# A change to a kernel

A Trainium2 kernel in raw Bass. Each change is traced through the code before it is run; then its result is given, and at the end why.

## The inputs

From the reference program:

~~~python
D_MODEL = 1024
BATCH = 1
SEQ = 256
DEPTH = 2
DEC_BATCH = 8
DEC_SEQ = 1
PAST_LEN = 2048
PAGE_SIZE = 128
N_META = 16
NH_M = 4
DH_M = 128
W_M = NH_M * DH_M
MLSTM_CHUNK = 128
C_CONV = 512
CONV_W = 31
H_A = 8
KV_A = 2
DH_A = 64
ROT_DIM = DH_A // 4
ROPE_THETA = 500000.0
WINDOW = 128
ATTN_BLOCK = WINDOW
D_FF = 2816
FFN_CONV_W = 3
IN_SIZES = (W_M, W_M, W_M, NH_M, NH_M, W_M, C_CONV, C_CONV, H_A * DH_A, KV_A * DH_A, KV_A * DH_A, 3 * D_MODEL)
IN_COLS = sum(IN_SIZES)
RMS_EPS = 1e-6
LN_EPS = 1e-5
kernel_name = "hybrid_mlstm_conformer_swa_step"
_drawn_inputs = setup_inputs
def setup_inputs(seed: int = 0) -> dict:
    key = jax.random.key(seed)
    ks = list(jax.random.split(key, 40))
    def nrm(shape, scale):
        return scale * jax.random.normal(ks.pop(), shape, jnp.float32)
    wb = min(WINDOW, PAST_LEN)
    d = {}
    d['x_prompt'] = nrm((BATCH, SEQ, D_MODEL), 1.0)
    d['x_sample'] = nrm((DEC_BATCH, DEC_SEQ, D_MODEL), 1.0)
    d['state_mlstm_c'] = nrm((DEPTH, DEC_BATCH, NH_M, DH_M, DH_M), 0.05)
    d['state_mlstm_n'] = nrm((DEPTH, DEC_BATCH, NH_M, DH_M), 0.1)
    d['state_mlstm_m'] = nrm((DEPTH, DEC_BATCH, NH_M), 1.0)
    d['state_conv'] = nrm((DEPTH, DEC_BATCH, CONV_W - 1, C_CONV), 0.5)
    d['cache_swa_k'] = nrm((DEPTH, DEC_BATCH, wb, KV_A, DH_A), 1.0)
    d['cache_swa_v'] = nrm((DEPTH, DEC_BATCH, wb, KV_A, DH_A), 1.0)
    d['state_ffn_conv'] = nrm((DEPTH, DEC_BATCH, FFN_CONV_W - 1, D_FF), 1.0)
    d['meta_tokens'] = nrm((N_META, D_MODEL), 1.0)
    d['norm1_g'] = 1.0 + nrm((DEPTH, D_MODEL), 0.02)
    d['w_in'] = nrm((DEPTH, D_MODEL, IN_COLS), D_MODEL ** -0.5)
    d['b_igate'] = nrm((DEPTH, NH_M), 0.1)
    d['b_fgate'] = 3.0 + nrm((DEPTH, NH_M), 0.5)
    d['w_mlstm_out'] = nrm((DEPTH, W_M, D_MODEL), W_M ** -0.5)
    d['w_dconv'] = nrm((DEPTH, CONV_W, C_CONV), CONV_W ** -0.5)
    d['b_dconv'] = nrm((DEPTH, C_CONV), 0.02)
    d['ln_conv_g'] = 1.0 + nrm((DEPTH, C_CONV), 0.02)
    d['ln_conv_b'] = nrm((DEPTH, C_CONV), 0.02)
    d['w_conv_out'] = nrm((DEPTH, C_CONV, D_MODEL), C_CONV ** -0.5)
    d['attn_sinks'] = nrm((DEPTH, H_A), 0.5)
    d['w_attn_out'] = nrm((DEPTH, H_A * DH_A, D_MODEL), (H_A * DH_A) ** -0.5)
    d['b_merge'] = nrm((DEPTH, 3 * D_MODEL), 0.02)
    d['w_out'] = nrm((DEPTH, D_MODEL, D_MODEL), D_MODEL ** -0.5)
    d['norm2_g'] = 1.0 + nrm((DEPTH, D_MODEL), 0.02)
    d['w_ffn_gate'] = nrm((DEPTH, D_MODEL, D_FF), D_MODEL ** -0.5)
    d['w_ffn_up'] = nrm((DEPTH, D_MODEL, D_FF), D_MODEL ** -0.5)
    d['w_ffn_conv'] = nrm((DEPTH, FFN_CONV_W, D_FF), FFN_CONV_W ** -0.5)
    d['b_ffn_conv'] = nrm((DEPTH, D_FF), 0.02)
    d['w_ffn_down'] = nrm((DEPTH, D_FF, D_MODEL), D_FF ** -0.5)
    d['final_norm_g'] = 1.0 + nrm((D_MODEL,), 0.02)
    return d
def setup_inputs(seed=0):
    import zlib
    import numpy as np
    out = dict(_drawn_inputs(seed))
    spreads = {}
    factors = {'attn_sinks': 5.553, 'b_merge': 3.838, 'final_norm_g': 2.797}
    for name, (base, spread) in spreads.items():
        noise = np.random.default_rng([zlib.crc32(name.encode()), seed]).standard_normal(out[name].shape)
        drawn = base * np.exp(spread * noise) if base else spread * noise
        out[name] = __import__('jax').numpy.asarray(drawn.astype(out[name].dtype))
    for name, factor in factors.items():
        out[name] = (out[name] * factor).astype(out[name].dtype)
    return out
~~~

## The kernel

This version passes the check below. Parts that the changes do not touch are left out, as marked.

~~~python
from contextlib import ExitStack
import numpy as np
import concourse.bass as bass
from concourse import mybir
F32 = mybir.dt.float32
F32R = mybir.dt.float32r
ALU = mybir.AluOpType
ACT = mybir.ActivationFunctionType
AX = mybir.AxisListType
P = 128
D_MODEL = 1024
SEQ = 256
DEPTH = 2
NS = 8
PAST_LEN = 2048
N_META = 16
NH_M = 4
# ... lines 18 to 33 left out
NP = N_META + SEQ
T = NP + NS
KD = D_MODEL // P
KC = C_CONV // P
KF = D_FF // P
BLOCKS = [(0, 128), (128, 128), (256, 16)]
# ... lines 40 to 45 left out
GLU_B = GLU_A + C_CONV
Q_A = GLU_B + C_CONV
# ... lines 48 to 54 stand in the diff
for _name, _w in CONST_WIDTHS:
    CONST_AT[_name] = (_at, _at + _w)
# ... lines 57 to 70 left out
def constants():
    c = np.zeros((P, CONST_COLS), np.float32)
    def part(name):
        a, b = CONST_AT[name]
        return c[:, a:b]
# ... lines 76 to 81 left out
    part("cos")[:] = 1.0
    for head in range(2):
        base = head * DH_A
        part("cos")[base:base + half] = np.cos(ang)
        part("cos")[base + half:base + ROT_DIM] = np.cos(ang)
        part("sin")[base:base + half] = -np.sin(ang)
        part("sin")[base + half:base + ROT_DIM] = np.sin(ang)
        for i in range(half):
            part("rot")[base + i, base + half + i] = 1.0
            part("rot")[base + half + i, base + i] = 1.0
    q = np.arange(P)[:, None]
    k = np.arange(P)[None, :]
    part("amask")[:, :P] = np.where(k >= q, 0.0, -MASKED)
# ... lines 95 to 101 stand in the diff
        g, jb = divmod(r, R_A * NS)
        part("half")[r, g * DH_A:(g + 1) * DH_A] = 1.0
        part("eye32")[r, jb] = 1.0
    for b in range(NS):
        part("eye32")[2 * R_A * NS + b, b] = 1.0
# ... lines 107 to 157 left out
RAW_THROUGH = []
for _n in range(N_PIECES):
# ... lines 160 to 165 stand in the diff
TAPS_AT = [BUSY.get(n, 4) if CONV_FROM <= n < CONV_TO else 0 for n in range(N_PIECES)]
assert sum(TAPS_AT) >= KC * CONV_W
# ... lines 168 to 192 left out
Y_BLOCKS = [(N_META, P), (N_META + P, P), (NP, NS)]
def program(nc, ins, outs):
# ... lines 195 to 198 left out
    with ExitStack() as ctx:
        def sb(name, shape, dt=F32):
            return ctx.enter_context(nc.sbuf_tensor(name, shape, dt))
        w_at = (nc.sbuf_base + 31) // 32 * 32
        w_raw = [sb(f"w_raw{i}", [P, 1024]) for i in range(SLOTS)]
        w_lo = [nc.alloc_sbuf_tensor_at(f"w_lo{i}", [P, 1024], F32R, offset=w_at + 4096 * i) for i in range(SLOTS)]
        w_hi = [sb(f"w_hi{i}", [P, 1024], F32R) for i in range(SLOTS)]
        x = sb("x", [P, KD, T])
# ... lines 207 to 218 stand in the diff
        sb("arena", [P, arena_floats])
        def at(name, shape, offset_floats, dt=F32):
            size = int(np.prod(shape[1:]))
            assert offset_floats + size <= arena_floats, (name, offset_floats, size)
            zone[name] = (offset_floats, offset_floats + size)
            return nc.alloc_sbuf_tensor_at(name, shape, dt, offset=arena_at + 4 * offset_floats)
        TK = KC * T
# ... lines 226 to 232 left out
        conv_lo = at("conv_lo", [P, KC, T], o + TK, F32R)
        sig_b = at("sig_b", [P, KC, T], o)
        conv_total = at("conv_total", [P, 2, T], o)
        conv_sq = at("conv_sq", [P, KC, T], o + TK)
        o += 2 * TK
        merged = at("merged", [P, KD, T], o)
        x_squares = at("x_squares", [P, KD, T], o)
        u_pad = at("u_pad", [P, KC, HIST + NP], o)
# ... lines 241 to 246 stand in the diff
        ffn_end = o
        act_hi = at("act_hi", [P, KF, T], 0, F32R)
# ... lines 249 to 252 left out
        qa_t = at("qa_t", [P, R_A, T], o); o += TK
# ... lines 254 to 256 left out
        att_hi = at("att_hi", [P, R_A, T], o, F32R); o += TK
        cache_v_rows = at("cache_v_rows", [P, NS, P], o); o += NS * P
        key_t = at("key_t", [P, NS, P], o)
        att_lo = at("att_lo", [P, R_A, T], o, F32R); o += TK
# ... lines 261 to 275 left out
        kv_rows = at("kv_rows", [P, 4 * P], zone["probs_t"][0])
        o = zone["va_rows"][0]
# ... lines 278 to 285 left out
        conv_raw = at("conv_raw", [120, NS, P], o); o += TK
        qm_t = at("qm_t", [P, NH_M, T], o); o += TK
        vm_t = at("vm_t", [P, NH_M, T], o)
        num_all = at("num_all", [P, NH_M, T], o); o += TK
        o_sig = at("o_sig", [P, NH_M, T], o); o += TK
# ... lines 291 to 297 stand in the diff
        a_row = at("a_row", [4, NP], o + T + NP)
        wt_row = at("wt_row", [4, NP], o + T + 2 * NP); o += TK
# ... lines 300 to 306 left out
        assert o <= zone["cache_k_rows"][0]
        n_rows = at("n_rows", [36, P], zone["km_rows"][0])
        conv_std = at("conv_std", [P, 2, T], zone["km_rows"][0] + P)
        o = zone["o_sig"][0]
# ... lines 311 to 331 left out
        work = [ctx.enter_context(nc.psum_tensor(f"work{i}", [P, 512], F32)) for i in range(5)]
        tile_banks = ps_tile + work[2:5]
        def con(name, rows=P):
            a, b = CONST_AT[name]
            return const[0:rows, a:b]
# ... lines 337 to 340 left out
        def sem(name, per_layer, before=0):
            s = ctx.enter_context(nc.semaphore(name))
            counts[name] = (per_layer, before)
            return s
        def value(name, l, k):
            per_layer, before = counts[name]
            return l * per_layer + before + k
# ... lines 348 to 354 left out
        conv_in = sem("conv_in", 16)
        keys_in = sem("keys_in", 16)
# ... lines 357 to 362 stand in the diff
        stored = sem("stored", 16 * STORES)
        y_stored = sem("y_stored", 0, 64)
# ... lines 365 to 382 left out
        dw_spread = sem("dw_spread", 1)
# ... lines 384 to 400 left out
        hist_ready = sem("hist_ready", 3)
        keys_ready = sem("keys_ready", 2)
# ... lines 403 to 408 stand in the diff
        unit_exp = sem("unit_exp", 30)
        pt_ready = sem("pt_ready", PT_THROUGH[-1])
# ... lines 411 to 418 left out
        masks_ready = sem("masks_ready", 0)
# ... lines 420 to 439 left out
        tap_done = sem("tap_done", KC * CONV_W)
        hist_sum = sem("hist_sum", 5)
# ... lines 442 to 447 stand in the diff
        s_out = sem("s_out", 2)
        s_lo = sem("s_lo", 1)
# ... lines 450 to 480 left out
        ident, ones = con("ident"), con("ones")
        def units_of(u):
            blk, pair = UNITS[u]
            q0, nq = BLOCKS[blk]
            k0 = max(0, q0 - WINDOW)
            nk = q0 + nq - k0
            return blk, pair, q0, nq, k0, nk
# ... lines 488 to 494 stand in the diff
            whole = slot[:, 0:nk * ncol].rearrange("p (k n) -> p k n", k=nk)
            if kind in W_COLS:
# ... lines 497 to 511 left out
            if kind == "down":
                rows = w_ffn_down[l, k0 * P:(k0 + nk) * P, i * ncol:(i + 1) * ncol]
# ... lines 514 to 517 left out
        def _(sp):
# ... lines 519 to 524 left out
            for l in range(DEPTH):
# ... lines 526 to 528 left out
                def load_vectors():
# ... lines 530 to 544 left out
                    sp.dma_start(ffn_raw[:, 0:2, :], hist[0:2 * P].rearrange("(i p) c -> p i c", p=P)).then_inc(ffn_in, 16)
                    sp.dma_start(ffn_raw[0:NS * 2 * KF - 2 * P, 2, :], hist[2 * P:NS * 2 * KF]).then_inc(ffn_in, 16)
                def load_states():
# ... lines 548 to 551 left out
                    with nc.allow_non_contiguous_dma(reason="a few words"):
# ... lines 553 to 555 left out
                        sp.dma_start(sink_b, attn_sinks[l].rearrange("(a h) -> a h", a=1).to_broadcast([P, H_A])).then_inc(tiny_in, 16)
                        sp.dma_start(sink_s, attn_sinks[l].rearrange("(h a c) -> h a c", a=1, c=1)
                                     .to_broadcast([H_A, NS, 1])).then_inc(tiny_in, 16)
# ... lines 559 to 580 left out
                def store_kv():
                    sp.wait_ge(kv_ready, value("kv_ready", l, 1))
                    sp.dma_start(p_k[l, 0].rearrange("t g d -> t (g d)"), kv_rows[:, 0:P]).then_inc(kv_stored, 16)
# ... lines 584 to 589 stand in the diff
                        sp.dma_start(p_m[l].rearrange("a h -> h a"), m_row[:, NP - 1:NP]).then_inc(stored, 16)
                        sp.dma_start(s_m[l].rearrange("b h -> h b"), m_row[:, NP:T]).then_inc(stored, 16)
# ... lines 592 to 605 left out
                def stores_done():
                    sp.wait_ge(conv_stored, value("conv_stored", l, 32))
                    sp.wait_ge(c_stored[0], value("c_stored0", l, 32))
                    sp.wait_ge(c_stored[1], value("c_stored1", l, 32))
# ... lines 610 to 615 stand in the diff
                         90: [shift_windows], 132: [store_ffn], N_PIECES - 2: [stores_done]}
                for n in range(N_PIECES):
# ... lines 618 to 624 left out
            for half in range(2):
                cols = slice(half * 512, (half + 1) * 512)
# ... lines 627 to 632 left out
        def _(pe):
            mm, turn = nc.tensor.matmul, nc.tensor.transpose
# ... lines 635 to 653 left out
            for l in range(DEPTH):
                def turn_norm():
                    pe.wait_ge(norm_in, value("norm_in", l, 16))
                    mm(work[1][:, 0:KD], vec_raw[0:KD, 0, :], ident[0:KD, 0:KD], start=True, stop=True).then_inc(vec_turned, 1)
# ... lines 658 to 751 left out
                def rotate():
# ... lines 753 to 755 left out
                    for i, bank in enumerate((0, 3, 4, 1, 2)):
# ... lines 757 to 759 left out
                        mm(work[bank][:, 0:T], con("rot"), src, start=True, stop=True).then_inc(rotated, 1)
                def move_f():
                    pe.wait_ge(took_dve, value("took_dve", l, DVE_NO["if", 0] + 1))
                    pe.wait_ge(rope_sin, value("rope_sin", l, 1))
                    mm(work[0][0:64, 0:T], con("sel_f", 8), if_rows[:, :], start=True, stop=True).then_inc(f_moved, 1)
                def turn_kv():
# ... lines 766 to 770 left out
                    turn(work[3][0:NS, 3 * P:4 * P], va_t[:, NP:T], ident).then_inc(kv_turned, 1)
# ... lines 772 to 785 left out
                def turn_sample_scores():
                    pe.wait_ge(s_keys_ready, value("s_keys_ready", l, 1))
                    mm(work[2][0:64, 0:P], s_keys[:, :], ident, start=True, stop=True).then_inc(s_turned, 1)
                def turn_sample_probs():
                    pe.wait_ge(s_self, value("s_self", l, 1))
                    mm(work[1][:, P:P + 64], s_rows[:, 0:P], ident[0:64, 0:64], start=True, stop=True)
                    mm(work[1][:, P + 64:P + 96], con("half", 64), p_self[:, :], start=True, stop=True).then_inc(s_turned, 1)
# ... lines 793 to 801 left out
                def score_unit(u):
                    blk, pair, q0, nq, k0, nk = units_of(u)
                    if u == 0:
                        pe.wait_ge(s_out, value("s_out", l, 2))
                        pe.wait_ge(row_step, value("row_step", l, 1))
# ... lines 807 to 812 left out
                def turn_probs(u):
                    blk, pair, q0, nq, k0, nk = units_of(u)
# ... lines 815 to 827 left out
                def values_unit(u):
                    blk, pair, q0, nq, k0, nk = units_of(u)
# ... lines 830 to 832 left out
                    elif pair == 0:
                        pe.wait_ge(att_lo_ready, value("att_lo_ready", l, blk))
# ... lines 835 to 842 left out
                def turn_ml(i):
                    t0, n = BLOCKS[i]
# ... lines 845 to 853 left out
                    for h in range(NH_M):
                        turn(work[bk][0:n, h * P:(h + 1) * P], km_t[:, h, t0:t0 + n], ident)
                    for h in range(NH_M):
                        m = turn(work[bv][0:n, h * P:(h + 1) * P], vm_t[:, h, t0:t0 + n], ident)
                    m.then_inc(ml_turned, 1)
                def turn_a_wt():
                    pe.wait_ge(dw_ready, value("dw_ready", l, 2))
                    pe.wait_ge(att_lo_ready, value("att_lo_ready", l, 3))
                    for i, (t0, n) in enumerate(BLOCKS):
# ... lines 863 to 872 stand in the diff
                    pe.wait_ge(ml_rows_ready, value("ml_rows_ready", l, 2))
                    pe.wait_ge(v_padded, value("v_padded", l, 1))
                    for h in range(NH_M):
                        turn(work[2][0:STACK, h * P:(h + 1) * P], dk_pad[:, h, :, :].rearrange("p r b -> p (r b)")[:, 0:STACK], ident)
                    for h in range(NH_M):
                        m = turn(work[3][0:STACK, h * P:(h + 1) * P], v_pad[:, h, :, :].rearrange("p r b -> p (r b)")[:, 0:STACK], ident)
                    m.then_inc(sk_turned, 1)
                def outer(i):
# ... lines 881 to 886 left out
                    mm(work[3][:, 0:512], dk_stack[:, h * P:(h + 1) * P],
                       vd[:, 4 * half:4 * half + 4, :].rearrange("p b v -> p (b v)"), start=True, stop=True).then_inc(outer_done, 1)
                def nums_sample(h):
# ... lines 890 to 892 left out
                    for b in range(NS):
                        m = mm(work[4][:, T + h * NS + b:T + h * NS + b + 1], c_head[h % 2][:, b, :], qm_t[:, h, NP + b:NP + b + 1],
                               start=True, stop=True)
                    m.then_inc(nums_done, 1)
                def score_ml(h):
                    if h == 0:
                        pe.wait_ge(km_rows_ready, value("km_rows_ready", l, 3))
# ... lines 900 to 911 stand in the diff
                def nums_prompt(h):
                    pe.wait_ge(ml_p_ready, value("ml_p_ready", l, 2 * h + 2))
# ... lines 914 to 920 left out
                    v = [vm_rows[0:ns, blk, h, 0:P] for blk, ns, _, _, _ in SOURCES]
                    v_one = [vm_rows[0:ns, blk, h, :] for blk, ns, _, _, _ in SOURCES]
                    k = [km_rows[0:ns, blk, h * P:(h + 1) * P] for blk, ns, _, _, _ in SOURCES]
                    for blk, ns, t0, nt, c in SOURCES:
                        mm(work[2][:, t0:NP], v[blk], decay_d[0:ns, c:c + nt], start=(blk == 0), stop=(blk == 2))
                    for blk, ns, t0, nt, c in SOURCES:
                        m = mm(work[2][:, NP:NP + P + 1], k[blk], v_one[blk], start=(blk == 0), stop=(blk == 2),
                               skip_group_check=True)
                    m.then_inc(num_done, 1)
                    rows = slice(32 * h, 32 * h + 32)
# ... lines 931 to 934 left out
                def sum_conv():
                    pe.wait_ge(ml_p_ready, value("ml_p_ready", l, 8))
                    pe.wait_ge(conv_added, value("conv_added", l, 3))
                    mm(work[0][:, 0:T], ones[:, 0:P], conv_total[:, 0, :], start=True, stop=True).then_inc(ln_summed, 1)
                def sum_conv_squares():
                    pe.wait_ge(conv_added, value("conv_added", l, 6))
                    pe.wait_ge(dots_inv, value("dots_inv", l, 1))
                    mm(work[1][:, 0:T], ones[:, 0:P], conv_total[:, 1, :], start=True, stop=True).then_inc(ln_summed, 1)
                def spread_m():
                    pe.wait_ge(ml_p_ready, value("ml_p_ready", l, 8))
                    pe.wait_ge(dw_ready, value("dw_ready", l, 3))
                    mm(work[1][:, 0:T], con("sel32", 4), if_rows[0:4, :], start=True, stop=True).then_inc(m_spread, 1)
                def turn_n():
                    pe.wait_ge(n_kept, value("n_kept", l, 4))
                    pe.wait_ge(c_new, value("c_new", l, 8))
                    mm(work[3][0:36, 0:P], n_all, ident, start=True, stop=True).then_inc(n_turned, 1)
# ... lines 951 to 1029 left out
            for j in range(6):
                half, i = divmod(j, 3)
                t0, n = Y_BLOCKS[i]
# ... lines 1033 to 1046 left out
        def _(act):
            go = nc.scalar.activation
            def root_mean(w_sum, n, eps, src, dst, signal):
                act.wait_ge(*w_sum)
                go(dst, src, ACT.Sqrt, bias=eps, scale=1.0 / n).then_inc(signal, 1)
# ... lines 1052 to 1055 left out
            go(mask_r[:, 0:P], ident, ACT.Copy).then_inc(masks_ready, 1)
# ... lines 1057 to 1060 left out
            for l in range(DEPTH):
                def split_hi(n):
                    act.wait_ge(raw_in[n % SLOTS], value(f"raw_in{n % SLOTS}", l, RAW_THROUGH[n]))
                    r, h, _ = split_views(n, 0, PIECES[n][2])
                    go(h, r, ACT.Copy).then_inc(w_hi_ready, 1)
                def first_norm():
                    root_mean((squares_summed, value("squares_summed", l, 0)), D_MODEL, RMS_EPS, work[0][:, 0:T], rms[:, :], rms_ready)
                    act.wait_ge(vec_turned, value("vec_turned", l, 1))
                    go(vec[:, 0:KD], work[1][:, 0:KD], ACT.Copy).then_inc(vec_ready, 1)
                    split_hi(2)
                    for c in range(KD):
                        act.wait_ge(h_ready, value("h_ready", l, c + 1))
                        go(h_hi[:, c, :], h_full[:, c, :], ACT.Copy).then_inc(h_hi_ready, 1)
                def second_norm_hi(c):
                    f = first_token(l, "out")
                    act.wait_ge(took_dve, value("took_dve", l, DVE_NO["out", c] + 1))
                    go(xg_hi[:, c, f:T], x[:, c, f:T], ACT.Copy, scale=vcol("norm2", c)).then_inc(h_hi_ready, 1)
                def take(tile):
                    kind, t = tile
                    f = first_token(l, kind)
                    if kind == "gate":
# ... lines 1082 to 1084 left out
                        go(last_gates[:, :, t], gate_raw[:, t % 2, T - 10:T], ACT.Copy).then_inc(last_gate_kept, 1)
                        go(gate_buf[:, t % 4, f:T], gate_raw[:, t % 2, f:T], ACT.Identity, bias=vcol("b_ffn", t),
                           scale=vcol("w_ffn", 2 * KF + t)).then_inc(gate_first, 1)
# ... lines 1088 to 1111 left out
                def take_vectors():
                    act.wait_ge(vec_turned, value("vec_turned", l, 2))
                    go(vec[:, KD:VEC_COLS], work[1][:, KD:VEC_COLS], ACT.Copy).then_inc(vec_ready, 1)
                    act.wait_ge(vec_turned, value("vec_turned", l, 3))
                    go(ffn_hist[:, :], work[2][:, 0:NS * 2 * KF], ACT.Copy).then_inc(vec_ready, 1)
                def take_history():
                    for half in range(2):
                        act.wait_ge(conv_turned, value("conv_turned", l, half + 1))
                        go(u_hist[:, 4 * half:4 * half + 4, :, :].rearrange("p b t c -> p (b t c)"), work[3 + half][:, 0:480],
                           ACT.Copy).then_inc(hist_ready, 1)
                def take_conv_rows():
                    act.wait_ge(conv_turned, value("conv_turned", l, 3))
                    go(conv_rows[:, :], work[0][0:HIST, :], ACT.Copy)
                    go(conv_rows_s[:, :], work[3][0:NS, :], ACT.Copy).then_inc(hist_ready, 1)
# ... lines 1126 to 1130 left out
                def take_kv():
                    act.wait_ge(kv_turned, value("kv_turned", l, 1))
                    go(kv_rows[:, 0:2 * P], work[3][:, 0:2 * P], ACT.Copy)
                    go(kv_rows[0:NS, 2 * P:4 * P], work[3][0:NS, 2 * P:4 * P], ACT.Copy).then_inc(kv_ready, 1)
                    act.wait_ge(kv_turned, value("kv_turned", l, 2))
                    go(va_rows[:, 0:2, :].rearrange("p i d -> p (i d)"), work[4][:, 0:2 * P], ACT.Copy)
                    go(va_rows[0:N_META, 2, :], work[4][0:N_META, 2 * P:3 * P], ACT.Copy).then_inc(kv_ready, 1)
                def log_forget():
# ... lines 1139 to 1141 left out
                    go(lf_row[:, :], lf_row[:, :], ACT.Exp, scale=-1.0).then_inc(log_step, 1)
# ... lines 1143 to 1145 left out
                def weights_ml():
                    act.wait_ge(row_step, value("row_step", l, 10))
# ... lines 1148 to 1153 stand in the diff
                    go(s_keys[:, 32:64], work[2][:, P:P + 32], ACT.Copy).then_inc(s_keys_ready, 1)
                def exp_sample():
# ... lines 1156 to 1159 left out
                def take_sample_probs():
                    act.wait_ge(s_turned, value("s_turned", l, 2))
                    go(p_keys[:, :], work[1][:, P:P + 64], ACT.Copy).then_inc(s_p_ready, 1)
                def sample_att_hi():
                    act.wait_ge(s_out, value("s_out", l, 2))
                    go(att_hi[:, :, NP:T], att_s[:, :, :], ACT.Copy).then_inc(att_hi_ready, 1)
                def exp_unit(u):
                    blk, pair, q0, nq, k0, nk = units_of(u)
# ... lines 1168 to 1175 left out
                def take_probs(u):
                    blk, pair, q0, nq, k0, nk = units_of(u)
# ... lines 1178 to 1182 left out
                    for i, (c, n) in enumerate(key_chunks(nk)):
                        go(probs_t[0:n, u % 2, i * 512:i * 512 + R_A * nq], work[2 + i][0:n, 0:R_A * nq], ACT.Copy).then_inc(pt_ready, 1)
                def block_att_hi(blk):
                    q0, nq = BLOCKS[blk]
                    act.wait_ge(pv_done, value("pv_done", l, 4 * blk + 4))
# ... lines 1188 to 1194 left out
                def take_sample_ml():
                    act.wait_ge(sk_turned, value("sk_turned", l, 1))
                    go(dk_stack[:, :], work[2][0:STACK, :], ACT.Copy).then_inc(sk_rows_ready, 1)
                    go(v_stack[:, :], work[3][0:STACK, :], ACT.Copy).then_inc(sk_rows_ready, 1)
# ... lines 1199 to 1206 left out
                def take_nums(h):
                    act.wait_ge(num_done, value("num_done", l, h + 1))
                    go(num_all[:, h, 0:NP], work[2][:, 0:NP], ACT.Copy).then_inc(num_ready, 1)
                    go(c_prompt[:, h, :], work[2][:, NP:NP + P], ACT.Copy).then_inc(c_prompt_ready, 1)
                    go(n_all[:, 32 + h:33 + h], work[2][:, NP + P:NP + P + 1], ACT.Copy).then_inc(n_kept, 1)
# ... lines 1212 to 1214 left out
                def silu_conv():
# ... lines 1216 to 1218 left out
                    for c in range(KC):
                        act.wait_ge(conv_silu, value("conv_silu", l, c + 1))
                        go(conv_hi[:, c, :], uc[:, c, :], ACT.Copy).then_inc(conv_hi_ready, 1)
                def sample_nums():
                    act.wait_ge(nums_done, value("nums_done", l, 4))
                    go(num_all[:, :, NP:T], work[4][:, T:T + 32].rearrange("p (h b) -> p h b", h=NH_M), ACT.Copy).then_inc(num_ready, 1)
# ... lines 1225 to 1228 left out
                def take_n():
                    act.wait_ge(n_turned, value("n_turned", l, 1))
                    go(n_rows[:, :], work[3][0:36, 0:P], ACT.Copy).then_inc(n_ready, 1)
                def ml_his():
                    for h in range(NH_M):
                        act.wait_ge(hm_ready, value("hm_ready", l, h + 1))
                        go(ml_hi[:, h, :], num_all[:, h, :], ACT.Copy).then_inc(ml_hi_ready, 1)
                def merged_his(n):
                    for kind, t in PIECES[n][4]:
                        act.wait_ge(merged_ready, value("merged_ready", l, KD + t + 1))
                        f = first_token(l, kind)
                        go(h_hi[:, t, f:T], merged[:, t, f:T], ACT.Copy).then_inc(merged_hi_ready, 1)
# ... lines 1241 to 1245 left out
                def act_his(n):
                    for kind, t in PIECES[n][4]:
                        f = first_token(l, kind)
                        act.wait_ge(took_dve, value("took_dve", l, DVE_NO["up", t] + 1))
                        go(act_hi[:, t, f:T], gate_buf[:, t % 4, f:T], ACT.Copy).then_inc(act_hi_ready, 1)
                def take_gate_rows():
                    act.wait_ge(gates_turned, value("gates_turned", l, 1))
                    go(gate_rows[:, :, :].rearrange("p i c -> p (i c)"), work[1][0:110, 0:2 * P], ACT.Copy).then_inc(gate_rows_ready, 1)
# ... lines 1254 to 1258 left out
                for n in range(N_PIECES):
# ... lines 1260 to 1279 left out
                        take_conv_rows()
                    if n == 10:
# ... lines 1282 to 1288 stand in the diff
                        take_kv()
                    if n == 18:
# ... lines 1291 to 1297 left out
                        exp_unit(SCORES_AT.index(n - 1))
                    if n in TURN_AT:
# ... lines 1300 to 1305 stand in the diff
                    if n == 42:
                        take_ml_rows(2)
# ... lines 1308 to 1353 left out
        def _(pool):
# ... lines 1355 to 1360 left out
            for l in range(DEPTH):
# ... lines 1362 to 1374 left out
                def rope_cosine():
                    pool.wait_ge(tables_in, 16)
                    for i in range(5):
                        q = qa_t[:, i, :] if i < R_A else ka_t[:, :]
                        pool.wait_ge(rotated, value("rotated", l, i + 1))
                        tt(q, q, con("cos"), ALU.mult).then_inc(rope_cos, 1)
                def scale_c(h):
# ... lines 1382 to 1384 left out
                    tt(c, c, dw_b[:, h, NS:2 * NS].unsqueeze(2).to_broadcast([P, NS, P]), ALU.mult).then_inc(c_scaled, 1)
                def spread_v(h):
# ... lines 1387 to 1390 left out
                    tt(vd[:, :, :], v_stack[:, h * P:(h + 1) * P].bitcast(F32).unsqueeze(1).to_broadcast([STACK, NS, P]),
                       con("eye32", STACK)[:, 0:NS].unsqueeze(2).to_broadcast([STACK, NS, P]), ALU.mult).then_inc(vd_ready, 1)
                def pad_samples():
# ... lines 1394 to 1397 left out
                    tt(v_pad[:, :, :, 0:NS], vm_t[:, :, NP:T].unsqueeze(2).to_broadcast([P, NH_M, 3, NS]),
                       ones[:, 0:96].rearrange("p (h r b) -> p h r b", h=NH_M, r=3), ALU.mult).then_inc(v_padded, 1)
# ... lines 1400 to 1424 left out
        def _(dve):
# ... lines 1426 to 1445 left out
            for l in range(DEPTH):
                def split_lo(n):
                    dve.wait_ge(w_hi_ready, value("w_hi_ready", l, n + 1))
                    r, h, lo = split_views(n, 0, PIECES[n][2])
                    tt(lo, r, h.bitcast(F32), ALU.subtract).then_inc(w_split[n % SLOTS], 1)
                def first_norm():
# ... lines 1452 to 1455 left out
                    def lo(c):
                        dve.wait_ge(h_hi_ready, value("h_hi_ready", l, c + 1))
                        tt(h_lo[:, c, :], h_full[:, c, :], h_hi[:, c, :].bitcast(F32), ALU.subtract).then_inc(h_lo_ready, 1)
# ... lines 1459 to 1463 left out
                def second_norm_lo(c):
# ... lines 1465 to 1469 left out
                    stt(xg_lo[:, c, f:T], x[:, c, f:T], vcol("norm2", c), xg_hi[:, c, f:T].bitcast(F32), ALU.mult, ALU.subtract).then_inc(h_lo_ready, 1)
# ... lines 1471 to 1544 left out
                def conv_sample():
# ... lines 1546 to 1548 left out
                    tt(flat, flat, vcol("w_dconv", 0, 120).unsqueeze(1).to_broadcast([P, NS, 120]), ALU.mult).then_inc(hist_sum, 1)
# ... lines 1550 to 1559 left out
                    tt(dst, dst, vcol("b_dconv", 0, 4).unsqueeze(2).to_broadcast([P, KC, NS]), ALU.add).then_inc(hist_sum, 1)
                def rope():
                    dve.wait_ge(tables_in, 16)
                    for i, bank in enumerate((0, 3, 4, 1, 2)):
# ... lines 1564 to 1568 left out
                        tt(tmp, work[bank][:, 0:T], con("sin"), ALU.mult).then_inc(rope_sin, 1)
# ... lines 1570 to 1576 left out
                def row_stage():
                    steps = [0]
                    def step(ins, wait=True):
                        steps[0] += 1
                        ins.then_inc(row_step, 1)
                        if wait:
                            dve.wait_ge(row_step, value("row_step", l, steps[0]))
# ... lines 1584 to 1595 left out
                    step(tt(d, ig[:, NP:T], m_row[:, NP:T], ALU.subtract), wait=False)
# ... lines 1597 to 1610 left out
                def softmax_sample_2():
# ... lines 1612 to 1619 left out
                    ts(p_self[:, :], con("eye32", 64), s_rows[:, P:P + 1], None, ALU.mult).then_inc(s_self, 1)
                def output_sample():
                    dve.wait_ge(s_pv_done, value("s_pv_done", l, 1))
                    tt(att_s[:, :, :], work[1][:, P + 64:P + 96].rearrange("p (j b) -> p j b", j=R_A),
                       va_t[:, NP:T].unsqueeze(1).to_broadcast([P, R_A, NS]), ALU.mult).then_inc(s_out, 1)
# ... lines 1625 to 1627 left out
                def sample_att_lo():
                    dve.wait_ge(att_hi_ready, value("att_hi_ready", l, 1))
                    tt(att_lo[:, :, NP:T], att_s[:, :, :], att_hi[:, :, NP:T].bitcast(F32), ALU.subtract).then_inc(s_lo, 1)
                def softmax_unit_1(u):
                    blk, pair, q0, nq, k0, nk = units_of(u)
# ... lines 1633 to 1640 left out
                    for g in range(KV_A):
                        stt(scores[0:nq, u % 2, 2 * g * nk:2 * (g + 1) * nk].rearrange("p (j k) -> p j k", j=2),
                            work[g][0:nq, 0:2 * nk].rearrange("p (j k) -> p j k", j=2), DH_A ** -0.5,
                            mask.unsqueeze(1).to_broadcast([nq, 2, nk]), ALU.mult, ALU.add).then_inc(masked, 1)
# ... lines 1645 to 1653 left out
                    tt(rest, sink, top, ALU.subtract).then_inc(unit_max, 1)
                def softmax_unit_2(u):
                    blk, pair, q0, nq, k0, nk = units_of(u)
# ... lines 1657 to 1663 left out
                    tt(s, s, sm[0:nq, 8:12].unsqueeze(2).to_broadcast([nq, R_A, nk]), ALU.mult).then_inc(unit_p, 1)
                def block_att_lo(blk):
                    q0, nq = BLOCKS[blk]
# ... lines 1667 to 1672 stand in the diff
                    dve.tensor_copy(small[0:N_META, 72:80], work[4][0:N_META, 16:24]).then_inc(a_wt_ready, 1)
                def km_weighted(i):
# ... lines 1675 to 1677 left out
                    tt(km_rows[0:n, i, :].rearrange("p (h d) -> p h d", h=NH_M),
                       work[(0, 2, 0)[i]][0:n, :].rearrange("p (h d) -> p h d", h=NH_M),
                       a_wt[0:n, i, 4:8].unsqueeze(2).to_broadcast([n, NH_M, P]), ALU.mult).then_inc(km_rows_ready, 1)
                def sample_dk():
# ... lines 1682 to 1684 left out
                    tt(dk_pad[:, :, :, 0:NS], km_t[:, :, NP:T].unsqueeze(2).to_broadcast([P, NH_M, 3, NS]),
                       dw_b[:, :, 0:NS].unsqueeze(2).to_broadcast([P, NH_M, 3, NS]), ALU.mult).then_inc(dk_ready, 1)
# ... lines 1687 to 1693 left out
                def sample_lows():
                    for k, (stack, bank, rows) in enumerate(((dk_stack, 2, slice(64, 72)), (v_stack, 3, slice(32, 40)))):
                        dve.wait_ge(sk_rows_ready, value("sk_rows_ready", l, k + 1))
                        tt(stack[rows, :], work[bank][rows, :], stack[rows, :].bitcast(F32), ALU.subtract).then_inc(sk_lo_ready, 1)
# ... lines 1698 to 1719 left out
                def conv_los():
                    for c in range(KC):
                        dve.wait_ge(conv_hi_ready, value("conv_hi_ready", l, c + 1))
                        tt(conv_lo[:, c, :], uc[:, c, :], conv_hi[:, c, :].bitcast(F32), ALU.subtract).then_inc(conv_lo_ready, 1)
# ... lines 1724 to 1729 left out
                def divide_nums():
# ... lines 1731 to 1735 left out
                    for h in range(NH_M):
                        dve.wait_ge(ml_hi_ready, value("ml_hi_ready", l, h + 1))
                        tt(ml_lo[:, h, :], num_all[:, h, :], ml_hi[:, h, :].bitcast(F32), ALU.subtract).then_inc(ml_lo_ready, 1)
                def merged_los(n):
                    for kind, t in PIECES[n][4]:
                        dve.wait_ge(merged_hi_ready, value("merged_hi_ready", l, t + 1))
                        f = first_token(l, kind)
                        tt(h_lo[:, t, f:T], merged[:, t, f:T], h_hi[:, t, f:T].bitcast(F32), ALU.subtract).then_inc(merged_lo_ready, 1)
                def act_los(n):
                    for kind, t in PIECES[n][4]:
                        f = first_token(l, kind)
                        dve.wait_ge(act_hi_ready, value("act_hi_ready", l, t + 1))
                        tt(act_lo[:, t, f:T], gate_buf[:, t % 4, f:T], act_hi[:, t, f:T].bitcast(F32), ALU.subtract).then_inc(act_lo_ready, 1)
# ... lines 1749 to 1753 left out
                for n in range(N_PIECES):
# ... lines 1755 to 1781 left out
                    if n - 1 in VALUES_AT[1::2]:
# ... lines 1783 to 1788 stand in the diff
                        km_weighted(0)
# ... lines 1790 to 1840 left out
~~~

## The check

Each version is built for the chip and then run in the instruction-level simulator with its race detector on. The run must end, and the outputs must be finite and agree with the reference within bounds. A version can fail by a data race, a semaphore race, a deadlock, NaN or inf, wrong values, a read of memory that it has not written, or a refusal by the build. The simulator fills memory that was never written with NaN and refuses most reads of bytes that still belong to an earlier tile.

## Change 1, to the kernel above

~~~diff
--- before.py
+++ after.py
@@ -48,7 +48,7 @@
 K_A = Q_A + H_A * DH_A
 G_PRE = K_A + 2 * KV_A * DH_A
 CONST_WIDTHS = [("ident", P), ("ones", NP), ("rot", P), ("cos", T), ("sin", T), ("amask", 2 * P),
-                ("pmask", P), ("sel", NH_M * P), ("sel32", P), ("sel_f", 64),
+                ("pmask", P), ("sel32", P), ("sel_f", 64),
                 ("half", P), ("eye32", R_A * NS)]
 CONST_AT = {}
 _at = 0
@@ -95,7 +95,6 @@
     part("amask")[:, P:] = np.where(k <= q, 0.0, -MASKED)
     part("pmask")[:] = np.where(q <= k, 0.0, MASKED)
     for h in range(NH_M):
-        part("sel")[h, h * P:(h + 1) * P] = 1.0
         part("sel32")[h, 32 * h:32 * h + 32] = 1.0
         part("sel_f")[NH_M + h, h] = 1.0
     for r in range(2 * R_A * NS):
@@ -160,6 +159,8 @@
     RAW_THROUGH.append((RAW_THROUGH[_n - SLOTS] if _n >= SLOTS else 0) + 16 * DMAS[_n])
 SQ_STEPS = 2 * KD - 2
 GROUPS = [STEP["glub", 0], STEP["out", 0], STEP["gate", 0]]
+SOURCES = [(0, 128, 0, 272, 0), (1, 128, 128, 144, 272), (2, 16, 256, 16, 416)]
+SOURCE_COLS = 432
 UNITS = [(blk, pair) for blk in range(3) for pair in range(2)]
 CONV_FROM, CONV_TO = 8, 51
 BUSY = {10: 2, 14: 0, 15: 0, 16: 3, 17: 1, 18: 1, 19: 0, 20: 1, 39: 0, 40: 3, 41: 1, **{n: 2 for n in range(21, 37, 2)}}
@@ -207,12 +208,16 @@
         h_hi = sb("h_hi", [P, KD, T], F32R)
         h_lo = sb("h_lo", [P, KD, T], F32R)
         const = sb("const", [P, CONST_COLS])
+        raw_at = (nc.sbuf_base + 31) // 32 * 32
         vec_raw = sb("vec_raw", [P, 3, P])
+        ffn_raw = sb("ffn_raw", [P, 3, P])
+        cm_rows = nc.alloc_sbuf_tensor_at("cm_rows", [P, SOURCE_COLS], F32, offset=raw_at)
+        cm_rows_r = nc.alloc_sbuf_tensor_at("cm_rows_r", [P, SOURCE_COLS], F32R, offset=raw_at)
         vec = sb("vec", [P, VEC_COLS])
-        ffn_raw = sb("ffn_raw", [P, 3, P])
         ffn_hist = sb("ffn_hist", [P, NS * 2 * KF])
         small = sb("small", [P, 128])
-        mask_r = sb("mask_r", [P, 2 * P], F32R)
+        mask_r = sb("mask_r", [P, P + SOURCE_COLS], F32R)
+        ones_r = sb("ones_r", [P, P], F32R)
         zone = {}
         arena_at = (nc.sbuf_base + 31) // 32 * 32
         arena_floats = 30016
@@ -241,6 +246,8 @@
         u_new = at("u_new", [P, KC, NS], o + KC * (HIST + NP))
         u_hist = at("u_hist", [P, NS, HIST, KC], o + KC * (HIST + NP + NS))
         assert KC * (HIST + NP + NS) + 960 <= KD * T
+        cm_parts = at("cm_parts", [4, 3, NP], zone["u_hist"][0])
+        cm_parts_r = at("cm_parts_r", [4, 3, NP], zone["u_hist"][0], F32R)
         o += KD * T
         uc = at("uc", [P, KC, T], o)
         o += TK
@@ -291,7 +298,8 @@
         ml_hi = at("ml_hi", [P, NH_M, T], o, F32R)
         if_rows = at("if_rows", [8, T], o)
         m_row = at("m_row", [4, T], o + T)
-        cdw_row = at("cdw_row", [4, NP + 2 * NS], o + 2 * T); o += TK
+        cdw_row = at("cdw_row", [4, NP + 2 * NS], o + 2 * T)
+        dw_diag = at("dw_diag", [4, NH_M, 2 * NS], o + 2 * T + NP + 2 * NS); o += TK
         ml_lo = at("ml_lo", [P, NH_M, T], o, F32R)
         lf_row = at("lf_row", [4, T], o)
         b_row = at("b_row", [4, NP], o + T)
@@ -357,6 +365,7 @@
         values_in = sem("values_in", 16)
         tiny_in = sem("tiny_in", 16 * 5)
         c_in = [sem(f"c_in{i}", 32) for i in range(2)]
+        cm_in = sem("cm_in", 16 * 9)
         shifted = sem("shifted", 64)
         conv_stored = sem("conv_stored", 32)
         kv_stored = sem("kv_stored", 64)
@@ -403,6 +412,7 @@
         kv_ready = sem("kv_ready", 2)
         log_step = sem("log_step", 3)
         dw_ready = sem("dw_ready", 3)
+        cm_hi_ready = sem("cm_hi_ready", 1)
         s_keys_ready = sem("s_keys_ready", 1)
         s_exp = sem("s_exp", 2)
         s_p_ready = sem("s_p_ready", 1)
@@ -442,6 +452,8 @@
         rope_sin = sem("rope_sin", 5)
         roped = sem("roped", 5)
         row_step = sem("row_step", 10)
+        cm_rest = sem("cm_rest", 3)
+        dw_diag_ready = sem("dw_diag_ready", 1)
         qk_ready = sem("qk_ready", 1)
         s_max = sem("s_max", 9)
         s_self = sem("s_self", 1)
@@ -488,7 +500,6 @@
         GROUP_ROWS = [slice(g * DH_A, (g + 1) * DH_A) for g in range(KV_A)]
         def key_chunks(nk):
             return [(0, P)] + ([(P, nk - P)] if nk > P else [])
-        SOURCES = [(0, 128, 0, 272, 0), (1, 128, 128, 144, 272), (2, 16, 256, 16, 416)]
         def weight_source(l, n):
             kind, i, nk, ncol, _, k0 = PIECES[n]
             slot = w_raw[n % SLOTS]
@@ -584,6 +595,12 @@
                     sp.dma_start(p_v[l, 0].rearrange("t g d -> t (g d)"), kv_rows[:, P:2 * P]).then_inc(kv_stored, 16)
                     sp.dma_start(s_k[l, :, WINDOW - 1].rearrange("b g d -> b (g d)"), kv_rows[0:NS, 2 * P:3 * P]).then_inc(kv_stored, 16)
                     sp.dma_start(s_v[l, :, WINDOW - 1].rearrange("b g d -> b (g d)"), kv_rows[0:NS, 3 * P:4 * P]).then_inc(kv_stored, 16)
+                def lay_out_cm():
+                    sp.wait_ge(cm_rest, value("cm_rest", l, 3))
+                    with nc.allow_non_contiguous_dma(reason="a few rows"):
+                        for blk, ns, t0, nt, c in SOURCES:
+                            for part in range(3):
+                                sp.dma_start(cm_rows[part:P:32, c:c + nt], cm_parts[:, part, t0:NP]).then_inc(cm_in, 16)
                 def store_m():
                     sp.wait_ge(row_step, value("row_step", l, 8))
                     with nc.allow_non_contiguous_dma(reason="a few words"):
@@ -610,6 +627,7 @@
                     sp.wait_ge(kv_stored, value("kv_stored", l, 64))
                     sp.wait_ge(stored, value("stored", l, 16 * STORES))
                 other = {0: [load_norm], 3: [load_vectors], 6: [load_states], 14: [store_conv], 24: [store_kv], 28: [store_m],
+                         45: [lay_out_cm],
                          43: [lambda: load_c(0), lambda: load_c(1)],
                          50: [lambda: store_c(0)], 52: [lambda: load_c(2), lambda: store_c(1)], 54: [lambda: load_c(3)],
                          57: [lambda: store_c(2)], 59: [lambda: store_c(3)], 60: [store_c_prompt], 64: [store_n],
@@ -863,10 +881,9 @@
                         for c, row in ((8 * i, a_row), (8 * i + 4, wt_row)):
                             mm(work[4][0:n, c:c + 4], row[:, t0:t0 + n], ident[0:4, 0:4], start=True, stop=True)
                 def spread_dw():
-                    for h in range(NH_M):
-                        m = mm(work[4][:, 32 + 16 * h:48 + 16 * h], con("sel", 4)[:, h * P:(h + 1) * P], cdw_row[:, NP:NP + 2 * NS],
-                               start=True, stop=True)
-                    m.then_inc(dw_spread, 1)
+                    pe.wait_ge(dw_diag_ready, value("dw_diag_ready", l, 1))
+                    mm(work[4][:, 32:96], ones[0:4, 0:P], dw_diag[:, :, :].rearrange("p h c -> p (h c)"), start=True, stop=True)\
+                        .then_inc(dw_spread, 1)
                 def turn_sample_ml():
                     pe.wait_ge(dk_ready, value("dk_ready", l, 2))
                     pe.wait_ge(km_rows_ready, value("km_rows_ready", l, 2))
@@ -900,12 +917,11 @@
                         pe.wait_ge(ml_rows_ready, value("ml_rows_ready", l, 3))
                     else:
                         pe.wait_ge(ml_p_ready, value("ml_p_ready", l, 2 * h))
-                    pe.wait_ge(masks_ready, 2)
-                    for blk, ns, t0, nt, c in SOURCES:
-                        w = min(nt, P)
-                        mm(work[0][0:ns, c:c + nt], con("sel", 4)[:, h * P:h * P + ns], cdw_row[:, t0:t0 + nt], start=True, stop=False,
-                           skip_group_check=True)
-                        mm(work[0][0:ns, c:c + w], mask_r[:, 0:ns], mask_r[:, P:P + w], start=False, stop=True, skip_group_check=True)
+                    pe.wait_ge(masks_ready, 7)
+                    pe.wait_ge(cm_in, value("cm_in", l, 16 * 9))
+                    three = slice(32 * h, 32 * h + 3)
+                    mm(work[0][:, 0:SOURCE_COLS], ones_r[three, :], cm_rows_r[three, :], start=True, stop=False)
+                    mm(work[0][:, 0:SOURCE_COLS], mask_r[:, 0:P], mask_r[:, P:P + SOURCE_COLS], start=False, stop=True)
                     for blk, ns, t0, nt, c in SOURCES:
                         m = mm(work[1][0:ns, c:c + nt], km_t[:, h, blk * P:blk * P + ns], qm_t[:, h, t0:t0 + nt], start=True, stop=True)
                     m.then_inc(ml_scored, 1)
@@ -1148,6 +1164,9 @@
                     go(cdw_row[:, NP:NP + 2 * NS], cdw_row[:, NP:NP + 2 * NS], ACT.Exp).then_inc(dw_ready, 1)
                     go(wt_row[:, :], a_row[:, :], ACT.Exp, bias=cm_last).then_inc(dw_ready, 1)
                     go(if_rows[0:4, :], m_row[:, :], ACT.Exp, scale=-1.0).then_inc(dw_ready, 1)
+                def split_cm():
+                    act.wait_ge(row_step, value("row_step", l, 10))
+                    go(cm_parts_r[:, 0, :], cdw_row[:, 0:NP], ACT.Copy).then_inc(cm_hi_ready, 1)
                 def take_sample_scores():
                     act.wait_ge(s_scored, value("s_scored", l, 1))
                     go(s_keys[:, 0:32], work[1][:, P:P + 32], ACT.Copy)
@@ -1282,7 +1301,12 @@
                         take_keys()
                         if l == 0:
                             act.wait_ge(tables_in, 16)
-                            go(mask_r[:, P:2 * P], con("pmask"), ACT.Copy).then_inc(masks_ready, 1)
+                            go(ones_r[:, :], ones[:, 0:P], ACT.Copy).then_inc(masks_ready, 1)
+                            for blk, ns, t0, nt, c in SOURCES:
+                                w = min(nt, P)
+                                go(mask_r[:, P + c:P + c + w], con("pmask")[:, 0:w], ACT.Copy).then_inc(masks_ready, 1)
+                                if nt > w:
+                                    go(mask_r[:, P + c + w:P + c + nt], ones[:, 0:nt - w], ACT.Copy, scale=0.0).then_inc(masks_ready, 1)
                     if n == 16:
                         log_forget()
                         take_sample_scores()
@@ -1300,6 +1324,8 @@
                         take_probs(TURN_AT.index(n))
                     if n - 1 in VALUES_AT[1::2]:
                         block_att_hi(VALUES_AT.index(n - 1) // 2)
+                    if n == 36:
+                        split_cm()
                     if n == 40:
                         take_ml_rows(0)
                         take_ml_rows(1)
@@ -1667,6 +1693,17 @@
                     dve.wait_ge(att_hi_ready, value("att_hi_ready", l, blk + 2))
                     tt(att_lo[:, :, q0:q0 + nq], work[4][:, 0:R_A * nq].rearrange("p (j q) -> p j q", j=R_A),
                        att_hi[:, :, q0:q0 + nq].bitcast(F32), ALU.subtract).then_inc(att_lo_ready, 1)
+                def split_cm():
+                    dve.wait_ge(cm_hi_ready, value("cm_hi_ready", l, 1))
+                    tt(cm_parts[:, 2, :], cdw_row[:, 0:NP], cm_parts_r[:, 0, :].bitcast(F32), ALU.subtract).then_inc(cm_rest, 1)
+                    dve.wait_ge(cm_rest, value("cm_rest", l, 1))
+                    dve.tensor_copy(cm_parts_r[:, 1, :], cm_parts[:, 2, :]).then_inc(cm_rest, 1)
+                    dve.wait_ge(cm_rest, value("cm_rest", l, 2))
+                    tt(cm_parts_r[:, 2, :], cm_parts[:, 2, :], cm_parts_r[:, 1, :].bitcast(F32), ALU.subtract).then_inc(cm_rest, 1)
+                def lay_out_dw():
+                    dve.wait_ge(dw_ready, value("dw_ready", l, 1))
+                    tt(dw_diag[:, :, :], cdw_row[:, NP:NP + 2 * NS].unsqueeze(1).to_broadcast([4, NH_M, 2 * NS]),
+                       ident[0:4, 0:4].unsqueeze(2).to_broadcast([4, NH_M, 2 * NS]), ALU.mult).then_inc(dw_diag_ready, 1)
                 def take_a_wt():
                     dve.wait_ge(dw_spread, value("dw_spread", l, 1))
                     dve.tensor_copy(small[:, 56:72], work[4][:, 0:16]).then_inc(a_wt_ready, 1)
@@ -1783,6 +1820,9 @@
                         block_att_lo(VALUES_AT.index(n - 1) // 2)
                     if n in SCORES_AT:
                         softmax_unit_1(SCORES_AT.index(n))
+                    if n == 38:
+                        lay_out_dw()
+                        split_cm()
                     if n == 39:
                         take_a_wt()
                         sample_dk()
~~~

### Trace

1. Hunks in order.
- `CONST_WIDTHS`, `constants()`: drop "sel" (512 columns).
- `SOURCES` moves to module level; `SOURCE_COLS = 432` is new.
- SBUF: `ffn_raw` moves next to `vec_raw`; `cm_rows`/`cm_rows_r` alias from `raw_at`; `mask_r` grows to 560 columns; `ones_r` is new.
- Arena: `cm_parts`/`cm_parts_r` over `u_hist`; `dw_diag` behind `cdw_row`.
- Semaphores: `cm_in` 144, `cm_hi_ready` 1, `cm_rest` 3, `dw_diag_ready` 1 per layer.
- SP: `lay_out_cm` at piece 45, nine DMAs.
- PE: `spread_dw` becomes one matmul into `work[4][:, 32:96]`; `score_ml` becomes two matmuls into `work[0][:, 0:432]`.
- ACT: `split_cm` at n 36, and more mask writes. DVE: `lay_out_dw` and `split_cm` at n 38.

2. Space. `const` loses 512 floats (2048 B). `mask_r` gains 304 floats (1216 B) and `ones_r` 512 B. Net is 320 B less, the aliases cost nothing, and `arena_floats` is unchanged. Whether an unprinted line still uses "sel" cannot be seen; both printed users are rewritten.

3. Does `cm_rows` stay inside the two raw buffers? `vec_raw` holds 384 floats and `ffn_raw` 384, and 1536 B is a multiple of 32, so they are adjacent from `raw_at`. 432 floats cover `vec_raw` and 48 floats of `ffn_raw`. The end is inside `ffn_raw`, so `vec` is untouched.

4. Are those raw bytes still being read when the DMAs land? The PE reads them for `vec_turned`. ACT's `take_vectors` waits for `vec_turned` 3 and fills `vec`, which the taps from piece 8 on need, and `ffn_hist`. ACT's `split_cm` at n 36 follows on the same FIFO engine, then `cm_hi_ready`, `cm_rest`, and SP's `sp.wait_ge(cm_rest, value("cm_rest", l, 3))`. That chain orders the read before the write.

5. Other direction: `load_norm` of layer 1 rewrites `vec_raw` while layer 0's `score_ml(3)` may be reading `cm_rows_r`? SP passes `stores_done` first, which waits for all of `stored` and both `c_stored`. The prompt state stored there comes from `c_prompt_ready`, after `num_done`, and `nums_prompt` waits on products of `score_ml`. The Trainium skill's TensorE page has matmuls completing in program order, so the reads are over.

6. DMA shapes. `cm_rows[part:P:32, c:c+nt]` names partitions part, 32+part, 64+part, 96+part: four rows, stepped in dim 0 only. The source `cm_parts[:, part, t0:NP]` has four rows of 272, 144 or 16, equal to nt for t0 0, 128, 256. Every column 0 to 431 of the twelve rows is written. Nine DMAs times 16 make 144, and PE waits for the full `value("cm_in", l, 16 * 9)`, 144 then 288. Sharing one semaphore is harmless because no partial value is waited on and layer 1's DMAs follow layer 0's PE wait.

7. `cm_parts` placement. `u_hist` begins 4·(30+272+8)=1240 floats into its zone and holds 960; 4 rows of 816 fit, and `u_pad`, live until piece 51, ends earlier. Could `u_hist` still be read at n 36? Its user is the early sample convolution on DVE; the exact call line is left out, but ACT's write waits for `row_step` 10 from the same engine at a much later point. `merged` covers these bytes too, but shares the start with `u_pad`, so it is written later, after PE has waited for `cm_in`.

8. Split arithmetic. ACT writes part 0 rounded. DVE writes the rest into part 2, waits `cm_rest` 1, rounds it into part 1, waits 2, then subtracts in place at identical addresses into part 2. Both same-engine dependencies have waits, which the skill's VectorE page requires. `cdw_row[:, 0:NP]` is likely final after `row_step` 10, since the later Exp in `weights_ml` changes only the columns from `NP` on. Three rounded parts sum to the fp32 value for ordinary magnitudes.

9. Is `cm_rows_r` legal, being written only as `cm_rows`? The DMA is F32 to F32, so no cast is asked of SP; the bytes are already rounded, since all three parts were last written through `cm_parts_r`. Nothing printed refuses reading them through the other name, but this builder's rule is not visible.

10. `score_ml`. For h 0 to 3, `three` is 0:3, 32:35, 64:67, 96:99, starts the skill's TensorE page lists as legal row positions. `ones_r[three, :]` gives M=128, and N=432 fits one 512-column bank. Result: cm[h, t] on all 128 rows, the value that "sel" gave on each block's `ns` rows. Result: cm[h, t] on all 128 rows, as "sel" gave. The second matmul adds identity times the mask over the same columns, start=False, so it adds.

Row tiles: could the K=3 matmul collide with the K=128 one in the bank? The second needs every row group, the first one's included, so the two are not different row tiles running side by side.

11. Mask columns. Block 0: pmask at 0:128, zeros at 128:272. Block 1: 272:400 and 400:416. Block 2: 416:432. All 432 are written. `masks_ready`: ident 1, `ones_r` 1, then 2+2+1, total 7; the PE waits for 7. `ones[:, 0:144]` lies within 272. Rows above 15 of block 2 get unused finite values.

Freeing `work[0]` still rests on the km_rows, ml_rows and `ml_p_ready` waits, which stay. Block 0 already covered all four quadrants.

12. `dw_diag`. Offset 2·280+272+16=848, 64 floats, end 912 of TK=1120: no overlap with `cdw_row` or `ml_lo`. The product with `ident[0:4, 0:4]` gives cdw[k, c] at h=k and zero elsewhere; ones over K=4 give out[p, 16h+c]=cdw[h, c], the old columns 32 to 95. DVE waits `dw_ready` 1, the Exp of those columns. `ml_hi` takes these bytes only after the mLSTM outputs.

13. Deadlock? DVE 38 waits on ACT (n 36 and `weights_ml`), not on PE's `spread_dw`; DVE 39 takes `dw_spread`. PE's call line is left out, but it follows `turn_a_wt`, which already waits on DVE's last `block_att_lo`. SP at 45 waits on DVE 38, whose weights are lower pieces already issued. PE's `score_ml(0)` needs `take_ml_rows(2)` of ACT n 42, so PE has freed slots well past what SP needs for 45, given several slots; `SLOTS` itself is left out. No cycle shows.

14. Weighing. The riskiest new access is the DMA into `cm_rows` over the raw vectors, closed by the `cm_rest` wait before it and the `cm_in` wait after it. Remaining doubt lies in the unprinted schedule and in the builder's view of the alias. The forecast is that the version passes.

Verdict before the run: it passes the check (chance of passing: 80 in 100).

### Result

The version read memory that it had not written, or went out of bounds.

~~~text
RuntimeError: Attempt to read data for sbuf tensor cm_parts_72 (id: 53) accessed memory that's potentially conflicting with
  - cm_parts_r_73 (line 229, 
~~~

## Trying a fix

The simulator refuses a read through `cm_parts` of bytes that belong to `cm_parts_r`; line 229, cut off there, goes with `cm_parts_r` and is the shared `return` in `at`. Both names start at `zone["u_hist"][0]`. ACT writes part 0, and DVE finally writes parts 1 and 2, through `cm_parts_r`. `lay_out_cm` then reads `cm_parts[:, part, t0:NP]`, so the semaphores are right but the owner is not. The added source in `sp.dma_start` set it off. The same slip follows: the DMA writes `cm_rows`, while `score_ml` reads `cm_rows_r`. A repair must write and read each range through one tensor, changing only the access type. Keeping the F32R tensors, with `bitcast(F32)` on both DMA sides and on the unrounded rest, covers both pairs.

~~~diff
--- before.py
+++ after.py
@@ -212,5 +212,4 @@
         vec_raw = sb("vec_raw", [P, 3, P])
         ffn_raw = sb("ffn_raw", [P, 3, P])
-        cm_rows = nc.alloc_sbuf_tensor_at("cm_rows", [P, SOURCE_COLS], F32, offset=raw_at)
         cm_rows_r = nc.alloc_sbuf_tensor_at("cm_rows_r", [P, SOURCE_COLS], F32R, offset=raw_at)
         vec = sb("vec", [P, VEC_COLS])
@@ -247,5 +246,4 @@
         u_hist = at("u_hist", [P, NS, HIST, KC], o + KC * (HIST + NP + NS))
         assert KC * (HIST + NP + NS) + 960 <= KD * T
-        cm_parts = at("cm_parts", [4, 3, NP], zone["u_hist"][0])
         cm_parts_r = at("cm_parts_r", [4, 3, NP], zone["u_hist"][0], F32R)
         o += KD * T
@@ -601,5 +599,6 @@
                         for blk, ns, t0, nt, c in SOURCES:
                             for part in range(3):
-                                sp.dma_start(cm_rows[part:P:32, c:c + nt], cm_parts[:, part, t0:NP]).then_inc(cm_in, 16)
+                                sp.dma_start(cm_rows_r[part:P:32, c:c + nt].bitcast(F32),
+                                             cm_parts_r[:, part, t0:NP].bitcast(F32)).then_inc(cm_in, 16)
                 def store_m():
                     sp.wait_ge(row_step, value("row_step", l, 8))
@@ -1696,9 +1695,9 @@
                 def split_cm():
                     dve.wait_ge(cm_hi_ready, value("cm_hi_ready", l, 1))
-                    tt(cm_parts[:, 2, :], cdw_row[:, 0:NP], cm_parts_r[:, 0, :].bitcast(F32), ALU.subtract).then_inc(cm_rest, 1)
+                    tt(cm_parts_r[:, 2, :].bitcast(F32), cdw_row[:, 0:NP], cm_parts_r[:, 0, :].bitcast(F32), ALU.subtract).then_inc(cm_rest, 1)
                     dve.wait_ge(cm_rest, value("cm_rest", l, 1))
-                    dve.tensor_copy(cm_parts_r[:, 1, :], cm_parts[:, 2, :]).then_inc(cm_rest, 1)
+                    dve.tensor_copy(cm_parts_r[:, 1, :], cm_parts_r[:, 2, :].bitcast(F32)).then_inc(cm_rest, 1)
                     dve.wait_ge(cm_rest, value("cm_rest", l, 2))
-                    tt(cm_parts_r[:, 2, :], cm_parts[:, 2, :], cm_parts_r[:, 1, :].bitcast(F32), ALU.subtract).then_inc(cm_rest, 1)
+                    tt(cm_parts_r[:, 2, :], cm_parts_r[:, 2, :].bitcast(F32), cm_parts_r[:, 1, :].bitcast(F32), ALU.subtract).then_inc(cm_rest, 1)
                 def lay_out_dw():
                     dve.wait_ge(dw_ready, value("dw_ready", l, 1))
~~~

Every read of the parts and of the laid-out rows now goes through the tensor that wrote them, so no foreign owner remains. Addresses, counts and waits stay as they were, and both DMA sides are F32, so SP is asked for no cast. The new risk is a build rule that objects to a matmul operand in F32R whose writer is an F32 DMA. A fault later in the kernel may also have been hidden. Passing is likelier than not. Chance of passing: 66 in 100.

The patched version passed the check.

The run confirms that bitcasts over one tensor per range satisfy the check, both aliases mended together and neither tested alone; it was not run on a chip. The patch moves the same bytes under the same waits, so it only quiets the ownership rule. It gives up nothing. "A repair must write and read each range through one tensor" is too strong: each read need only use its last writer's tensor. The printed message does not name the DMA as the refused read, but the other reads through `cm_parts` are of part 2, just written through it.

## Why change 1 failed

The deciding rule comes from the check: most reads may not go through one SBUF tensor while their bytes belong to another. By the code only the checker objects, for the bytes are written and the `cm_rest` and `cm_in` waits order them; the chip itself was not run. Before the change the decay row was read straight from `cdw_row`, not through a second name laid over its bytes (`ml_hi` covers them too, but that read does not use it), and the printed split reads `w_raw` before it writes `w_lo` there.

The trace in hindsight. Step 9 went wrong. It states that the parts "were last written through `cm_parts_r`", then closes with "Nothing printed refuses reading them through the other name". The check's own text does. Step 9 put the question only to `cm_rows_r` and treated equal bytes as enough. Setting the last writers in `split_cm` beside the source operand in `lay_out_cm` would have shown the mismatch. Steps 6 and 8 went over the same lines for shape and order but did not compare names.

Step 7's claim that `merged` is written only after PE has waited for `cm_in` is not shown by a printed line. The recounts in steps 2, 3, 7, 11 and 12 hold: 320 B, 48 floats, 1240, 7 and 912.

To carry over. When a change lays two tensors over the same SBUF bytes, whatever their dtypes, check for each read that the last writer used the same tensor; in this simulator correct bytes and correct waits do not excuse most reads through the other name, while a bitcast of one tensor passed.
